# A change to a kernel

A Trainium2 kernel in Tile. Each change is traced through the code before it is run; then its result is given, and at the end why.

## The inputs

From the reference program:

~~~python
D_MODEL = 1024
BATCH = 1
SEQ = 256
DEPTH = 1
GRID_W = 64
CTX_LEN = 256
HEAD_DIM = 64
KV_HEADS = 2
A_HEADS = 8
B_HEADS = 8
GROUP = A_HEADS // KV_HEADS
Q_BLOCK = 128
WINDOW = 128
BAND = Q_BLOCK + 2 * WINDOW
ROPE_HALF = HEAD_DIM // 2
ROPE_THETA = 10000.0
N_EXPERTS = 32
TOP_K = 4
D_EXPERT = D_MODEL
SWIGLU_ALPHA = 1.702
SWIGLU_LIMIT = 7.0
RMS_EPS = 1e-6
ATTN_SCALE = HEAD_DIM ** -0.5
NEG_INF = -1e30
KV_W = KV_HEADS * HEAD_DIM
Q_A = A_HEADS * HEAD_DIM
Q_B = B_HEADS * HEAD_DIM
KV_COLS = 4 * KV_W
IN_COLS = KV_COLS + Q_A + Q_B + 2 * D_MODEL
kernel_name = 'hybrid_gated_gqa_window_moe_dit_block'
_drawn_inputs = setup_inputs
def setup_inputs(seed: int = 0) -> dict:
    key = jax.random.key(seed)
    ks = jax.random.split(key, 22)
    L, D = DEPTH, D_MODEL
    def nrm(k, shape, scale):
        return jax.random.normal(k, shape, jnp.float32) * scale
    return {
        'x': nrm(ks[0], (BATCH, SEQ, D), 1.0),
        'c': nrm(ks[1], (BATCH, D), 1.0),
        'ctx': nrm(ks[2], (BATCH, CTX_LEN, D), 1.0),
        'c_ctx': nrm(ks[3], (D,), 1.0),
        'w_mod': nrm(ks[4], (L, D, 6 * D), 0.5 * D ** -0.5),
        'b_mod': nrm(ks[5], (L, 6 * D), 0.01),
        'norm1_g': 1.0 + nrm(ks[6], (L, D), 0.02),
        'norm2_g': 1.0 + nrm(ks[7], (L, D), 0.02),
        'w_in': nrm(ks[8], (L, D, IN_COLS), D ** -0.5),
        'q_norm_g': 1.0 + nrm(ks[9], (L, HEAD_DIM), 0.02),
        'k_norm_g': 1.0 + nrm(ks[10], (L, HEAD_DIM), 0.02),
        'sink': nrm(ks[11], (L, B_HEADS), 0.5),
        'w_br_a': nrm(ks[12], (L, Q_A, D), Q_A ** -0.5),
        'w_br_b': nrm(ks[13], (L, Q_B, D), Q_B ** -0.5),
        'w_o': nrm(ks[14], (L, D, D), D ** -0.5),
        'w_router': nrm(ks[15], (L, D, N_EXPERTS), D ** -0.5),
        'b_router': nrm(ks[16], (L, N_EXPERTS), 0.01),
        'w_e1': nrm(ks[17], (L, N_EXPERTS, D, 2 * D_EXPERT), D ** -0.5),
        'b_e1': nrm(ks[18], (L, N_EXPERTS, 2 * D_EXPERT), 0.01),
        'w_e2': nrm(ks[19], (L, N_EXPERTS, D_EXPERT, D), D_EXPERT ** -0.5),
        'b_e2': nrm(ks[20], (L, N_EXPERTS, D), 0.01),
        'final_g': 1.0 + nrm(ks[21], (D,), 0.02),
    }
def setup_inputs(seed=0):
    import zlib
    import numpy as np
    out = dict(_drawn_inputs(seed))
    spreads = {}
    factors = {'ctx': 2.775,
     'b_mod': 3.109,
     'norm1_g': 8.0,
     'norm2_g': 3.688,
     'q_norm_g': 8.0,
     'k_norm_g': 8.0,
     'sink': 8.0,
     'b_router': 4.85,
     'b_e1': 23.485,
     'b_e2': 64.0,
     'final_g': 7.346}
    for name, (base, spread) in spreads.items():
        noise = np.random.default_rng([zlib.crc32(name.encode()), seed]).standard_normal(out[name].shape)
        drawn = base * np.exp(spread * noise) if base else spread * noise
        out[name] = __import__('jax').numpy.asarray(drawn.astype(out[name].dtype))
    for name, factor in factors.items():
        out[name] = (out[name] * factor).astype(out[name].dtype)
    return out
~~~

## The kernel

This version passes the check below. Parts that the changes do not touch are left out, as marked.

~~~python
from contextlib import ExitStack
import concourse.bass as bass
import concourse.tile as tile
from concourse import mybir
from concourse._compat import with_exitstack
F32 = mybir.dt.float32
F32R = mybir.dt.float32r
BF16 = mybir.dt.bfloat16
I32 = mybir.dt.int32
AF = mybir.ActivationFunctionType
ALU = mybir.AluOpType
AX = mybir.AxisListType
PSUM = bass.MemoryType.PSUM
DRAM = bass.MemoryType.DRAM
NE = 32
CAP = 64
EPS = 1e-6
ALPHA = 1.702
LIMIT = 7.0
BIG = 1024.0
LOW = -3.0e38
N_RING_A = 6
N_RING_B = 8
C_ID, C_IOTA, C_BD, C_BD2, C_TRI, C_COS, C_SIN, C_MK, C_END = 0, 128, 192, 320, 322, 450, 706, 962, 1218
C_KEEP = 192
V_CC, V_N1G, V_N2G, V_QG, V_BM, V_END = 0, 16, 24, 32, 36, 84
@with_exitstack
def tile_dit_block(ctx: ExitStack, tc: tile.TileContext, xcT, consts, small, rows,
# ... lines 29 to 31 left out
    per = ctx.enter_context(tc.tile_pool(name="per", bufs=1))
    ring_a = ctx.enter_context(tc.tile_pool(name="ring_a", bufs=N_RING_A))
    dram = ctx.enter_context(tc.tile_pool(name="dram", bufs=1, space=DRAM))
    late = ExitStack()
    pieces = []
    for i in range(8):
        pieces.append(("mod0", i, w_mod[0, i]))
    for i in (2, 3, 0, 1, 4, 5):
        pieces.append(("in", i, w_in[i]))
    for u in range(8):
        pieces.append(("in", 6 + u, w_in[6 + u]))
# ... lines 43 to 49 left out
    for e in range(NE):
        for k in range(8):
            pieces.append(("w1", (e, k), w1[e, k]))
        for k in range(4):
            pieces.append(("w2", (e, k), w2[e, k]))
    state = {"next": 0, "a": N_RING_A, "b": 0, "ring_b": None}
    held = {}
    def pump():
        while state["next"] < len(pieces) and (state["a"] or state["b"]):
            kind, idx, src = pieces[state["next"]]
            which = "a" if state["a"] else "b"
            pool = ring_a if which == "a" else state["ring_b"]
            t = pool.tile([128, 2048], F32, name="ring_" + which, tag="ring_" + which)
            nc.sync.dma_start(out=t, in_=src)
            held[kind, idx] = (t, which)
            state[which] -= 1
            state["next"] += 1
    def take(kind, idx):
        return held[kind, idx][0]
    def done(kind, idx):
        state[held.pop((kind, idx))[1]] += 1
        pump()
    fr = ExitStack()
    f1 = fr.enter_context(tc.tile_pool(name="f1", bufs=1))
    ps1 = fr.enter_context(tc.tile_pool(name="ps1", bufs=1, space=PSUM))
    sm = per.tile([128, V_END], F32, name="sm")
    nc.scalar.dma_start(out=sm, in_=small)
    xn = []
    for i in range(2):
        t = f1.tile([128, 4, 512], F32, name="xn", tag="p", bufs=2)
        nc.sync.dma_start(out=t, in_=xcT[:, 4 * i:4 * i + 4, :])
        xn.append(t)
    keep = per.tile([128, C_KEEP], F32, name="keep")
    nc.scalar.dma_start(out=keep, in_=consts[:, 0:C_KEEP])
    cst = f1.tile([128, C_END - C_KEEP], F32, name="cst")
    nc.scalar.dma_start(out=cst, in_=consts[:, C_KEEP:C_END])
    pump()
    sinkb = f1.tile([128, 8], F32, name="sinkb")
    nc.scalar.dma_start(out=sinkb, in_=rows[0:1, 0:8].to_broadcast([128, 8]))
    bmr = f1.tile([128, 512], F32, name="bmr")
# ... lines 90 to 93 left out
    def const(c, n):
        return cst[:, c - C_KEEP:c - C_KEEP + n]
    ones = per.tile([128, 128], F32, name="ones")
    nc.vector.memset(ones, 1.0)
    ones_b = per.tile([128, 128], BF16, name="ones_b")
    nc.vector.memset(ones_b, 1.0)
    eps = per.tile([128, 1], F32, name="eps")
    nc.vector.memset(eps, EPS)
    tri = per.tile([128, 128], BF16, name="tri")
    id_b = f1.tile([128, 128], BF16, name="id_b")
    mk_b = f1.tile([128, 2, 128], BF16, name="mk_b")
    bd, bd2 = const(C_BD, 128), const(C_BD2, 2)
    cos, sin = const(C_COS, 256), const(C_SIN, 256)
    junk = per.tile([128, 1], F32, name="junk")
    cc = sm[:, V_CC:V_CC + 16].rearrange("p (k r) -> p k r", r=2)
    th = f1.tile([128, 8, 2], F32, name="th")
    nc.scalar.activation(out=th, in_=cc, func=AF.Tanh, scale=0.5)
    cmod = f1.tile([128, 8, 32], F32, name="cmod")
# ... lines 112 to 118 left out
    for nm, col in (("q", 0), ("k", 2)):
        tb = f1.tile([128, 2, 256], F32, name="rope_" + nm)
        nc.gpsimd.tensor_scalar(out=tb[:, 0, :], in0=cos, scalar1=sm[:, V_QG + col:V_QG + col + 1],
                                scalar2=None, op0=ALU.mult)
        nc.gpsimd.tensor_scalar(out=tb[:, 1, :], in0=sin, scalar1=sm[:, V_QG + col + 1:V_QG + col + 2],
                                scalar2=None, op0=ALU.mult)
        rope[nm] = (tb[:, 0, :], tb[:, 1, :])
    rope["b"] = (cos, sin)
    nsink = f1.tile([128, 8], F32, name="nsink")
    nc.vector.tensor_scalar(out=nsink, in0=sinkb, scalar1=-1.0, scalar2=None, op0=ALU.mult)
    ssp = ps1.tile([128, 512], F32, name="ssp", tag="y")
    for k in range(8):
        sq = f1.tile([128, 512], F32, name="sq", tag="t2", bufs=3)
        v = xn[k // 4][:, k % 4, :]
        if k % 2:
            nc.vector.tensor_tensor(out=sq, in0=v, in1=v, op=ALU.mult)
        else:
            nc.scalar.activation(out=sq, in_=v, func=AF.Square)
        nc.tensor.matmul(ssp, ones, sq, start=(k == 0), stop=(k == 7))
    rinv = f1.tile([128, 512], F32, name="rinv", tag="t2", bufs=3)
    nc.scalar.activation(out=rinv, in_=ssp, func=AF.Sqrt, bias=eps, scale=1.0 / 1024)
    nc.vector.reciprocal(rinv, rinv)
    for k in range(8):
        v = xn[k // 4][:, k % 4, :]
        (nc.gpsimd if k >= 6 else nc.vector).tensor_tensor(out=v, in0=v, in1=rinv, op=ALU.mult)
    mod_ps, modc = {}, {}
    def mod_step(g, k):
        if k == 0:
            mod_ps[g] = ps1.tile([128, 512], F32, name="mod", tag="mod")
        w = take(f"mod{g}", k)
        for j in range(4):
            nc.tensor.matmul(mod_ps[g][32 * j:32 * j + 32, :], cmod[:, k, :], w[:, 512 * j:512 * j + 512],
                             start=(k == 0), stop=(k == 7))
        done(f"mod{g}", k)
    def mod_turn(g, n_r):
        msb = f1.tile([128, 512], F32, name="msb", tag="t2", bufs=3)
        nc.vector.tensor_copy(msb, mod_ps[g])
        mtp = ps1.tile([128, 4, 128], F32, name="mtp", tag="tp")
        for b in range(4):
            nc.tensor.transpose(mtp[:, b, :], msb[:, 128 * b:128 * b + 128], ident)
        modc[g] = per.tile([128, n_r, 16], F32, name=f"modc{g}")
        bmv = sm[:, V_BM + 16 * g:V_BM + 16 * g + 16].rearrange("p (j b) -> p b j", j=4)
        mtv = mtp.rearrange("p b (j r) -> p b j r", j=4)
        for r in range(n_r):
            nc.vector.tensor_tensor(out=modc[g][:, r, :].rearrange("p (j b) -> p b j", j=4),
                                    in0=mtv[:, :, :, r], in1=bmv, op=ALU.add)
        return msb
    for k in range(8):
        mod_step(0, k)
    mod_turn(0, 2)
    mod0 = modc[0]
    a1 = f1.tile([128, 2, 8], F32, name="a1")
    for r in range(2):
        nc.vector.scalar_tensor_tensor(out=a1[:, r, :], in0=mod0[:, r, 8:16], scalar=1.0,
                                       in1=sm[:, V_N1G:V_N1G + 8], op0=ALU.add, op1=ALU.mult)
    h_hi = [f1.tile([128, 8, 256], F32R, name="hx_hi"), f1.tile([128, 8, 256], F32R, name="hc_hi", tag="hc", bufs=2)]
    h_lo = [f1.tile([128, 8, 256], F32R, name="hx_lo"), f1.tile([128, 8, 256], F32R, name="hc_lo", tag="hc", bufs=2)]
    def modulate(r):
        for k in range(8):
            v = xn[k // 4][:, k % 4, 256 * r:256 * r + 256]
            nc.scalar.activation(out=h_hi[r][:, k, :], in_=v, func=AF.Identity, bias=mod0[:, r, k:k + 1],
                                 scale=a1[:, r, k:k + 1])
            nc.vector.tensor_scalar(out=v, in0=v, scalar1=a1[:, r, k:k + 1], scalar2=mod0[:, r, k:k + 1],
                                    op0=ALU.mult, op1=ALU.add)
            nc.vector.tensor_tensor(out=h_lo[r][:, k, :], in0=v, in1=h_hi[r][:, k, :].bitcast(F32),
                                    op=ALU.subtract)
    n_split = [0]
    def split(pool, src):
        n = n_split[0]
        n_split[0] += 1
        hi = pool.tile([128, 1024], F32R, name="whi", bufs=2)
        lo = pool.tile([128, 1024], F32R, name="wlo", bufs=2)
        nc.scalar.copy(out=hi, in_=src)
        (nc.vector if n % 4 == 3 else nc.gpsimd).tensor_tensor(out=lo, in0=src, in1=hi.bitcast(F32),
                                                               op=ALU.subtract)
        return hi, lo
    def mm3(ps, lt, rt, start, stop):
        nc.tensor.matmul(ps, lt[0], rt[0], start=start, stop=False)
        nc.tensor.matmul(ps, lt[0], rt[1], start=False, stop=False)
        nc.tensor.matmul(ps, lt[1], rt[0], start=False, stop=stop)
    halves = []
    for i in (2, 3, 0, 1, 4, 5, 6, 7, 8, 9, 10, 11, 12, 13):
        halves += [(i, 0), (i, 1)]
    parts = {}
    def prep(n):
        if n < len(halves):
            i, b = halves[n]
            parts[i, b] = split(f1, take("in", i)[:, 1024 * b:1024 * b + 1024])
            if b:
                done("in", i)
    def proj(i, b, rs, ps=None):
        n = halves.index((i, b))
        prep(n + 1)
        w = [t.rearrange("p (k c) -> p k c", k=8) for t in parts.pop((i, b))]
        if ps is None:
            ps = ps1.tile([128, 512], F32, name="mm", tag="mm", bufs=2)
        for r in rs:
            for k in range(8):
                mm3(ps[:, 256 * r:256 * r + 256], [t[:, k, :] for t in w],
                    (h_hi[r][:, k, :], h_lo[r][:, k, :]), k == 0, k == 7)
        return ps
    shuf = [(i + 16) % 32 for i in range(32)]
    Q = f1.tile([128, 8, 2, 256], F32R, name="Q")
    K = f1.tile([128, 2, 2, 2, 512], F32R, name="K")
    vt = f1.tile([128, 4, 256], F32, name="vt")
    ssq = ps1.tile([128, 2, 8], F32, name="ssq", tag="y")
    LO, HI = slice(0, 64), slice(64, 128)
    def rotate(dst, src, nm):
        c, s = rope[nm]
        sh = f1.tile([128, 256], F32, name="sh", tag="t1", bufs=3)
        nc.vector.stream_shuffle(out=sh, in_=src, mask=shuf)
        nc.vector.tensor_tensor(out=dst, in0=src, in1=c, op=ALU.mult)
        nc.gpsimd.tensor_tensor(out=sh, in0=sh, in1=s, op=ALU.mult)
        nc.vector.tensor_tensor(out=dst, in0=dst, in1=sh, op=ALU.add)
    sq_pend = []
    def flush_sq():
        while sq_pend:
            c, sq = sq_pend.pop(0)
            for qt in range(2):
                nc.tensor.matmul(ssq[:, qt, 2 * c:2 * c + 2], sq[:, 128 * qt:128 * qt + 128], bd2,
                                 start=True, stop=True)
    def q_chunk(i, b):
        c = 2 * (i - 2) + b
        ps = proj(i, b, (0,))
        flush_sq()
        if c < 4:
            sq = f1.tile([128, 256], F32, name="sqq", tag="t1", bufs=3)
            nc.scalar.activation(out=sq, in_=ps[:, 0:256], func=AF.Square)
            sq_pend.append((c, sq))
        q = f1.tile([128, 256], F32, name="q", tag="t1", bufs=3)
        rotate(q, ps[:, 0:256], "q" if c < 4 else "b")
        nc.scalar.copy(out=Q[LO, c, 0, :], in_=q[LO])
        nc.scalar.copy(out=Q[HI, c, 1, :], in_=q[HI])
        nc.vector.tensor_tensor(out=Q[HI, c, 0, :], in0=q[LO], in1=Q[LO, c, 0, :].bitcast(F32), op=ALU.subtract)
        nc.vector.tensor_tensor(out=Q[LO, c, 1, :], in0=q[HI], in1=Q[HI, c, 1, :].bitcast(F32), op=ALU.subtract)
    def k_parts(br, k):
        for kv, own, other in ((0, LO, HI), (1, HI, LO)):
            nc.scalar.copy(out=K[own, br, kv, 0, :], in_=k[own])
            nc.vector.tensor_copy(K[other, br, kv, 0, :], k[own])
            nc.vector.tensor_tensor(out=K[own, br, kv, 1, :], in0=k[own],
                                    in1=K[own, br, kv, 0, :].bitcast(F32), op=ALU.subtract)
            nc.gpsimd.tensor_copy(K[other, br, kv, 1, :], K[own, br, kv, 1, :])
    prep(0)
    modulate(0)
    for i in (2, 3):
        for b in range(2):
            q_chunk(i, b)
            if i == 2 and b == 0:
                modulate(1)
    ka = proj(0, 0, (0, 1))
    flush_sq()
    sqk = f1.tile([128, 512], F32, name="sqk", tag="t2", bufs=3)
    nc.scalar.activation(out=sqk, in_=ka, func=AF.Square)
    kb = proj(0, 1, (0, 1))
    ssk = ps1.tile([128, 512], F32, name="ssk", tag="s", bufs=3)
    nc.tensor.matmul(ssk, bd, sqk, start=True, stop=True)
    rs = f1.tile([128, 2, 8], F32, name="rs")
    nc.scalar.activation(out=rs, in_=ssq, func=AF.Sqrt, bias=eps, scale=1.0 / 64)
    rk = f1.tile([128, 512], F32, name="rk", tag="t2", bufs=3)
    nc.scalar.activation(out=rk, in_=ssk, func=AF.Sqrt, bias=eps, scale=1.0 / 64)
    nc.vector.reciprocal(rs, rs)
    nrs = f1.tile([128, 2, 8], F32, name="nrs")
    nc.vector.tensor_scalar(out=nrs, in0=rs, scalar1=-0.125, scalar2=None, op0=ALU.mult)
    nc.vector.tensor_scalar(out=rs, in0=rs, scalar1=0.125, scalar2=None, op0=ALU.mult)
    nc.vector.reciprocal(rk, rk)
    kn = f1.tile([128, 512], F32, name="kn", tag="t2", bufs=3)
    nc.vector.tensor_tensor(out=kn, in0=ka, in1=rk, op=ALU.mult)
    kr = f1.tile([128, 512], F32, name="kr", tag="t2", bufs=3)
    rotate(kr[:, 0:256], kn[:, 0:256], "k")
    nc.vector.tensor_scalar(out=kr[:, 256:512], in0=kn[:, 256:512],
                            scalar1=sm[:, V_QG + 2:V_QG + 3], scalar2=None, op0=ALU.mult)
    k_parts(0, kr)
    kr = f1.tile([128, 512], F32, name="kr", tag="t2", bufs=3)
    rotate(kr[:, 0:256], kb[:, 0:256], "b")
    nc.scalar.copy(out=kr[:, 256:512], in_=kb[:, 256:512])
    k_parts(1, kr)
    vps = [ps1.tile([128, 512], F32, name="vps", tag="mm" if t % 2 else "s", bufs=2 if t % 2 else 3)
           for t in range(4)]
    for b in range(2):
        prep(halves.index((1, b)) + 1)
        w = [t.rearrange("p (k c) -> p k c", k=4) for t in parts.pop((1, b))]
        for t in range(4):
            r, o = t // 2, 128 * (t % 2)
            for kk in range(4):
                k = 4 * b + kk
                mm3(vps[t][:, 0:256], (h_hi[r][:, k, o:o + 128], h_lo[r][:, k, o:o + 128]),
                    (w[0][:, kk, :], w[1][:, kk, :]), k == 0, k == 7)
    for t in range(4):
        nc.scalar.copy(out=vt[:, t, :], in_=vps[t][:, 0:256])
    for i in (4, 5):
        for b in range(2):
            q_chunk(i, b)
    tanh = [per.tile([128, 4, 256], F32, name=f"tanh{i}", tag="t4", bufs=4) for i in range(4)]
    y_hi = per.tile([128, 8, 256], F32R, name="y_hi", tag="y8", bufs=2)
    y_lo = per.tile([128, 8, 256], F32R, name="y_lo", tag="y8", bufs=2)
    P_t, PT_t = {}, {}
    def scores(u, i):
        qt, kv = divmod(i, 2)
        br, c = divmod(u, 4)
        if i == 0:
            P_t[u] = f1.tile([128, 4, 512], F32, name="P", tag="p", bufs=2)
        ps = ps1.tile([128, 512], F32, name="s", tag="s", bufs=3)
        q = Q[:, u, kv, 128 * qt:128 * qt + 128]
        nc.tensor.matmul(ps, q, K[:, br, kv, 0, :], start=True, stop=False)
        nc.tensor.matmul(ps, q, K[:, br, kv, 1, :], start=False, stop=(br == 0))
        if br:
            o = 128 * (1 - qt)
            nc.tensor.matmul(ps[:, o:o + 128], id_b, mk_b[:, qt, :], start=False, stop=True)
        st = f1.tile([128, 4], F32, name="st", tag="st", bufs=8)
        nc.vector.reduce_max(st[:, 0:1], ps, axis=AX.X)
        p = P_t[u][:, i, :]
        if br == 0:
            col = 2 * c + kv
            nc.vector.tensor_tensor(out=st[:, 1:2], in0=st[:, 0:1], in1=nrs[:, qt, col:col + 1], op=ALU.mult)
            nc.scalar.activation(out=p, in_=ps, func=AF.Exp, bias=st[:, 1:2],
                                 scale=rs[:, qt, col:col + 1], accum_out=st[:, 2:3])
        else:
            h = 4 * kv + c
            nc.vector.tensor_scalar(out=st[:, 1:2], in0=st[:, 0:1], scalar1=-0.125,
                                    scalar2=nsink[:, h:h + 1], op0=ALU.mult, op1=ALU.min)
            nc.scalar.activation(out=p, in_=ps, func=AF.Exp, bias=st[:, 1:2], scale=0.125,
                                 accum_out=st[:, 2:3])
            nc.scalar.activation(out=st[:, 3:4], in_=sinkb[:, h:h + 1], func=AF.Exp, bias=st[:, 1:2])
            nc.vector.tensor_tensor(out=st[:, 2:3], in0=st[:, 2:3], in1=st[:, 3:4], op=ALU.add)
        nc.vector.reciprocal(st[:, 2:3], st[:, 2:3])
        nc.vector.tensor_scalar(out=p, in0=p, scalar1=st[:, 2:3], scalar2=None, op0=ALU.mult)
    def turn(u, i):
        qt, kv = divmod(i, 2)
        if i == 0:
            PT_t[u] = f1.tile([128, 2, 4, 256], F32, name="PT", tag="hc", bufs=2)
        p = P_t[u][:, i, :]
        tp = ps1.tile([128, 4, 128], F32, name="tp", tag="tp")
        for kc in range(4):
            nc.tensor.transpose(tp[:, kc, :], p[:, 128 * kc:128 * kc + 128], ident)
        dst = PT_t[u][:, kv, :, 128 * qt:128 * qt + 128]
        if i % 2:
            nc.vector.tensor_copy(dst, tp)
        else:
            nc.scalar.copy(out=dst, in_=tp)
    def weigh(u):
        br = u // 4
        y = ps1.tile([128, 256], F32, name="y", tag="y")
        for kc in range(4):
            for kv in range(2):
                nc.tensor.matmul(y[64 * kv:64 * kv + 64, :],
                                 vt[:, kc, 128 * br + 64 * kv:128 * br + 64 * kv + 64],
                                 PT_t[u][:, kv, kc, :], start=(kc == 0), stop=(kc == 3))
        nc.scalar.copy(out=y_hi[:, u, :], in_=y)
        nc.vector.tensor_tensor(out=y_lo[:, u, :], in0=y, in1=y_hi[:, u, :].bitcast(F32), op=ALU.subtract)
    def gate(u, b):
        m = 2 * u + b
        ps = proj(6 + u, b, (0,))
        nc.scalar.activation(out=tanh[m // 4][:, m % 4, :], in_=ps[:, 0:256], func=AF.Tanh, scale=0.5)
    g2_dram = dram.tile([1, 1024], F32, name="g2_dram")
    for i in range(4):
        scores(0, i)
    for u in range(8):
        for i in range(4):
            if u < 7 and i < 2:
                scores(u + 1, i)
            if i % 2 == 0:
                gate(u, i // 2)
            turn(u, i)
            if u < 7 and i >= 2:
                scores(u + 1, i)
        g = 1 + u // 4
        for j in range(2):
            mod_step(g, 2 * (u % 4) + j)
        if u % 4 == 3:
            msb = mod_turn(g, 1)
            if g == 2:
                nc.vector.tensor_tensor(out=msb[HI], in0=msb[HI], in1=bmr[HI], op=ALU.add)
                for j in range(2):
                    nc.gpsimd.dma_start(out=g2_dram[0:1, 512 * j:512 * j + 512],
                                        in_=msb[64 + 32 * j:65 + 32 * j, :])
        weigh(u)
    nc.scalar.activation(out=junk, in_=eps, func=AF.Sqrt)
    fr.close()
    ring_b = late.enter_context(tc.tile_pool(name="ring_b", bufs=N_RING_B))
    state["ring_b"], state["b"] = ring_b, N_RING_B
    moe = late.enter_context(tc.tile_pool(name="moe", bufs=1))
    mid = ExitStack()
    ps2 = mid.enter_context(tc.tile_pool(name="ps2", bufs=2, space=PSUM))
    x1T = moe.tile([128, 8, 256], F32, name="x1T", tag="x1")
    nc.scalar.dma_start(out=x1T, in_=xcT[:, :, 0:256])
    wr = moe.tile([128, 8, 32], F32, name="wr")
    nc.scalar.dma_start(out=wr, in_=w_r)
    brb = moe.tile([128, 32], F32, name="brb")
    nc.scalar.dma_start(out=brb, in_=rows[0:1, 32:64].to_broadcast([128, 32]))
    pump()
    g2 = moe.tile([128, 1024], F32, name="g2")
    nc.gpsimd.dma_start(out=g2, in_=g2_dram[0:1, :].to_broadcast([128, 1024]))
    be1 = moe.tile([128, 512], F32, name="be1")
    nc.scalar.dma_start(out=be1, in_=b1)
    g1h = moe.tile([128, 8], F32, name="g1h")
    nc.vector.tensor_scalar(out=g1h, in0=modc[1][:, 0, 0:8], scalar1=0.5, scalar2=None, op0=ALU.mult)
    sh2 = modc[1][:, 0, 8:16]
    a2 = moe.tile([128, 8], F32, name="a2")
    nc.vector.scalar_tensor_tensor(out=a2, in0=modc[2][:, 0, 0:8], scalar=1.0, in1=sm[:, V_N2G:V_N2G + 8],
                                   op0=ALU.add, op1=ALU.mult)
    m_hi = moe.tile([128, 8, 256], F32R, name="m_hi", tag="m8", bufs=2)
    m_lo = moe.tile([128, 8, 256], F32R, name="m_lo", tag="m8", bufs=2)
    halves2 = [("br", i, b) for i in range(4) for b in range(2)] + [("wo", i, b) for i in range(4) for b in range(2)]
    def prep2(n):
        if n < len(halves2):
            kind, i, b = halves2[n]
            parts[kind, i, b] = split(moe, take(kind, i)[:, 1024 * b:1024 * b + 1024])
            if b:
                done(kind, i)
    prep2(0)
    for i in range(4):
        t = []
        for br in range(2):
            prep2(2 * i + br + 1)
            w = [v.rearrange("p (k c) -> p k c", k=4) for v in parts.pop(("br", i, br))]
            for mm in range(2):
                m = 2 * i + mm
                ps = ps2.tile([128, 512], F32, name="br", tag="ab"[mm])
                for k in range(4):
                    mm3(ps[:, 0:256], [v[:, k, 128 * mm:128 * mm + 128] for v in w],
                        (y_hi[:, 4 * br + k, :], y_lo[:, 4 * br + k, :]), k == 0, k == 3)
                g = 8 * br + m
                d = moe.tile([128, 256], F32, name="mt", tag="mt", bufs=4)
                nc.vector.scalar_tensor_tensor(out=d, in0=tanh[g // 4][:, g % 4, :], scalar=1.0,
                                               in1=ps[:, 0:256], op0=ALU.add, op1=ALU.mult)
                t.append(d)
        for mm in range(2):
            m = 2 * i + mm
            nc.vector.tensor_tensor(out=t[mm], in0=t[mm], in1=t[2 + mm], op=ALU.add)
            nc.scalar.copy(out=m_hi[:, m, :], in_=t[mm])
            nc.vector.tensor_tensor(out=m_lo[:, m, :], in0=t[mm], in1=m_hi[:, m, :].bitcast(F32), op=ALU.subtract)
    z = per.tile([128, 2, 1024], F32, name="z", tag="y8", bufs=2)
    acc = per.tile([128, 2, 1024], F32, name="acc", tag="y8", bufs=2)
    rl = ps2.tile([128, 512], F32, name="rl", tag="rl", bufs=1)
    rt = moe.tile([128, 2], F32, name="rt")
    mask = moe.tile([128, 2, 32], F32, name="mask")
    mask_b = moe.tile([128, 2, 32], BF16, name="mask_b")
    comb = moe.tile([128, 2, 32], F32, name="comb")
    rankm = moe.tile([128, 2, 32], F32, name="rankm")
    lb = moe.tile([128, 32], F32, name="lb")
    def stats(m, zt, sq):
        tp = ps2.tile([128, 4, 128], F32, name="tz", tag="tp", bufs=2)
        for tb in range(2):
            s = slice(128 * tb, 128 * tb + 128)
            nc.tensor.matmul(rl[:, 64 + tb:65 + tb], sq[:, s], ones[:, 0:1], start=(m == 0 and tb == 0),
                             stop=(m == 7), skip_group_check=True)
            nc.tensor.matmul(rl[:, 32 * tb:32 * tb + 32], zt[:, s], wr[:, m, :], start=False, stop=(m == 7),
                             skip_group_check=True)
        for tb in range(2):
            nc.tensor.transpose(tp[:, tb, :], zt[:, 128 * tb:128 * tb + 128], ident)
        nc.scalar.copy(out=z[:, :, 128 * m:128 * m + 128], in_=tp[:, 0:2, :])
    pend = None
    for m in range(8):
# ... lines 472 to 474 left out
        ps = ps2.tile([128, 512], F32, name="o", tag="ab"[m % 2])
# ... lines 476 to 481 left out
        sq = moe.tile([128, 256], F32, name="sq2", tag="mt", bufs=4)
        nc.scalar.activation(out=sq, in_=x1T[:, m, :], func=AF.Square)
        zt = moe.tile([128, 256], F32, name="zt", tag="mt", bufs=4)
        nc.vector.tensor_scalar(out=zt, in0=x1T[:, m, :], scalar1=a2[:, m:m + 1], scalar2=None, op0=ALU.mult)
        pend = (m, zt, sq)
        if m == 1:
            lp = ps2.tile([128, 512], F32, name="lp", tag="x", bufs=1)
# ... lines 489 to 493 left out
    be2 = moe.tile([32, 1024], F32, name="be2", tag="whi", bufs=2)
# ... lines 495 to 498 left out
    lg = moe.tile([128, 2, 40], F32, name="lg")
    rp = moe.tile([128, 2, 40], F32, name="rp")
    m8 = moe.tile([128, 2, 8], F32, name="top8")
    nm = moe.tile([128, 2, 2], F32, name="nm")
# ... lines 503 to 514 left out
    rk2 = ps2.tile([128, 512], F32, name="rk2", tag="x", bufs=1)
    cp = ps2.tile([128, 512], F32, name="cp", tag="rl", bufs=1)
# ... lines 517 to 523 left out
    XT, YY, TT, SS = {}, {}, {}, {}
    def pick(p):
        S = moe.tile([128, 2, 128], F32, name="S", tag="S", bufs=2)
        for tb in range(2):
            for j in range(2):
                e = 2 * p + j
                nc.vector.tensor_scalar(out=S[:, tb, 64 * j:64 * j + 64], in0=iota,
                                        scalar1=rankm[:, tb, e:e + 1], scalar2=rt[:, tb:tb + 1],
                                        op0=ALU.is_equal, op1=ALU.mult)
        SS[p] = S
# ... lines 534 to 537 left out
    cmax = moe.tile([128, 1], F32, name="cmax")
    cint = moe.tile([128, 1], I32, name="cint")
# ... lines 540 to 542 left out
    ps3 = late.enter_context(tc.tile_pool(name="ps3", bufs=1, space=PSUM))
    def gather(p):
        S = SS.pop(p)
        XT[p] = per.tile([128, 8, 128], F32, name="XT", tag="t4", bufs=4)
        for h in range(2):
            xp = ps3.tile([128, 4, 128], F32, name="xg", tag="xg", bufs=2)
# ... lines 549 to 556 left out
    def spread(p):
        sw = moe.tile([128, 2, 128], F32, name="SW", tag="SW", bufs=1)
# ... lines 559 to 564 left out
        tp = ps3.tile([128, 4, 128], F32, name="tq", tag="tp")
        for tb in range(2):
            nc.tensor.transpose(tp[:, tb, :], sw[:, tb, :], ident)
        TT[p] = moe.tile([128, 2, 128], F32, name="TT", tag="TT", bufs=2)
        nc.scalar.copy(out=TT[p], in_=tp[:, 0:2, :])
    TMP = {}
    def gemm1(e):
        p, j = divmod(e, 2)
        u = ps3.tile([128, 2, 512], F32, name="u", tag="u")
# ... lines 574 to 585 left out
        t = moe.tile([128, 4, 512], F32, name="tmp", tag="m8", bufs=2)
# ... lines 587 to 595 left out
    def act_turn(e):
        t = TMP.pop(e)
        tp = ps3.tile([128, 4, 128], F32, name="ta", tag="tp")
        for b in range(4):
            nc.tensor.transpose(tp[:, b, :], t[:, 0, 128 * b:128 * b + 128], ident)
        aT = t[:, 3, :].rearrange("p (b s) -> p b s", b=4)
        nc.scalar.copy(out=aT, in_=tp)
        return aT
    def gemm2(e, aT):
        p, j = divmod(e, 2)
        y = ps3.tile([128, 512], F32, name="y", tag="y")
        if j == 0:
            YY[p] = per.tile([128, 1024], F32, name="YY", tag="t4", bufs=4)
# ... lines 609 to 620 left out
    def scatter(p):
        XT.pop(p)
        t, y = TT.pop(p), YY.pop(p)
        for tb in range(2):
            for h in range(2):
                s = slice(512 * h, 512 * h + 512)
                sp = ps3.tile([128, 512], F32, name="sp", tag="sp", bufs=2)
                nc.tensor.matmul(sp, t[:, tb, :], y[:, s], start=True, stop=True)
                nc.vector.tensor_tensor(out=acc[:, tb, s], in0=acc[:, tb, s], in1=sp, op=ALU.add)
    def settle():
# ... lines 631 to 638 left out
        ctp = ps3.tile([128, 512], F32, name="ctp", tag="tp")
        combT = moe.tile([32, 256], F32, name="combT")
# ... lines 641 to 643 left out
        for tb in range(2):
            for h in range(2):
                s = slice(512 * h, 512 * h + 512)
                tp = ps3.tile([128, 4, 128], F32, name="tx", tag="sp", bufs=2)
# ... lines 648 to 650 left out
                bp = ps3.tile([128, 512], F32, name="bp", tag="xg", bufs=2)
                nc.tensor.matmul(bp, combT[:, 128 * tb:128 * tb + 128], be2[:, s], start=True, stop=True)
                t = moe.tile([128, 512], F32, name="bt", tag="wlo", bufs=2)
# ... lines 654 to 671 left out
    fg = moe.tile([128, 1024], F32, name="fg", tag="x1")
# ... lines 673 to 676 left out
    with tc.If(cnt > CAP):
        over = moe.tile([128, 2, 32], F32, name="over")
        od = dram.tile([2, 32, 128], F32, name="od")
# ... lines 680 to 685 left out
        def ring(w):
            n = "ring_" + w
            return (ring_a if w == "a" else ring_b).tile([128, 2048], F32, name=n, tag=n)
        h2T = ring("a").rearrange("p (k t) -> p k t", k=8)
        for tb in range(2):
            nc.vector.tensor_scalar(out=z[:, tb, :], in0=z[:, tb, :], scalar1=rt[:, tb:tb + 1], scalar2=None,
                                    op0=ALU.mult)
            for k in range(8):
                tp = ps3.tile([128, 4, 128], F32, name="th", tag="tp")
                nc.tensor.transpose(tp[:, 0, :], z[:, tb, 128 * k:128 * k + 128], ident)
                nc.vector.tensor_scalar(out=h2T[:, k, 128 * tb:128 * tb + 128], in0=tp[:, 0, :],
                                        scalar1=sh2[:, k:k + 1], scalar2=None, op0=ALU.add)
        def body(e):
            ws = []
            for k in range(8):
                w = ring("b")
                nc.sync.dma_start(out=w, in_=w1[bass.ds(e, 1), k].rearrange("e p n -> (e p) n"))
                ws.append(w)
            vs = []
            for k in range(4):
                w = ring("a")
                nc.sync.dma_start(out=w, in_=w2[bass.ds(e, 1), k].rearrange("e p n -> (e p) n"))
                vs.append(w.rearrange("p (k c) -> p k c", k=2))
            cv = moe.tile([128, 2], F32, name="cv")
            for tb in range(2):
                nc.sync.dma_start(out=cv[:, tb:tb + 1], in_=od[tb][bass.ds(e, 1)].rearrange("e t -> t e"))
            bb = ring("a")
            bsrc = b1.rearrange("(e c) n -> e (c n)", c=4)
            nc.sync.dma_start(out=bb, in_=bsrc[bass.ds(e, 1)].to_broadcast([128, 2048]))
            for tb in range(2):
                aT = per.tile([128, 8, 128], F32, name="ATd", tag="t4", bufs=4)
                for ch in range(4):
                    u = ps3.tile([128, 512], F32, name="ud", tag="xg", bufs=2)
# ... lines 719 to 721 left out
                    t = moe.tile([128, 4, 512], F32, name="tmp", tag="m8", bufs=2)
                    ub, a = t[:, 0, :], t[:, 1, :]
                    nc.vector.tensor_tensor(out=ub, in0=u, in1=bb[:, 512 * ch:512 * ch + 512], op=ALU.add)
                    nc.vector.tensor_scalar(out=ub[:, 0:256], in0=ub[:, 0:256], scalar1=LIMIT, scalar2=None,
                                            op0=ALU.min)
                    nc.scalar.activation(out=a[:, 0:256], in_=ub[:, 0:256], func=AF.Sigmoid, scale=ALPHA)
                    nc.vector.tensor_scalar(out=ub[:, 256:512], in0=ub[:, 256:512], scalar1=LIMIT, scalar2=-LIMIT,
                                            op0=ALU.min, op1=ALU.max)
# ... lines 730 to 732 left out
                    tp = ps3.tile([128, 4, 128], F32, name="td", tag="tp")
                    for b in range(2):
                        nc.tensor.transpose(tp[:, b, :], a[:, 256 + 128 * b:384 + 128 * b], ident)
                    nc.scalar.copy(out=aT[:, 2 * ch:2 * ch + 2, :], in_=tp[:, 0:2, :])
                for h in range(2):
                    s = slice(512 * h, 512 * h + 512)
                    y = ps3.tile([128, 512], F32, name="yd", tag="sp", bufs=2)
                    for k in range(8):
                        nc.tensor.matmul(y, aT[:, k, :], vs[k // 2][:, k % 2, s], start=(k == 0), stop=(k == 7))
                    t = moe.tile([128, 512], F32, name="bt", tag="wlo", bufs=2)
# ... lines 743 to 747 left out
    fin = moe.tile([128, 2, 4], F32, name="fin")
    for tb in range(2):
        res = per.tile([128, 1024], F32, name="res", tag="t4", bufs=4)
# ... lines 751 to 776 left out
def _pack(a):
# ... lines 778 to 788 left out
    small[:, V_QG:V_QG + 4] = np.stack([np.tile(v, 2) for v in (qg, qg[swap], kg, kg[swap])], 1)
# ... lines 790 to 820 left out
_ORDER = ["xcT", "consts", "small", "rows", "w_mod", "w_in", "w_br", "w_o", "w_r",
          "w1", "b1", "w2", "b2"]
def kernel(**inputs):
    import concourse.bacc as bacc
    from concourse.bass_utils import run_bass_kernel_spmd
    arrays = _pack(inputs)
    nc = bacc.Bacc("TRN2", target_bir_lowering=False, num_devices=1)
    args = [nc.dram_tensor(n, arrays[n].shape, F32, kind="ExternalInput").ap() for n in _ORDER]
    args.append(nc.dram_tensor("out", (256, 1024), F32, kind="ExternalOutput").ap())
    with tile.TileContext(nc) as tc:
        tile_dit_block(tc, *args)
    r = run_bass_kernel_spmd(nc, [arrays], core_ids=[0])
    return r.results[0]["out"].reshape(1, 256, 1024)
~~~

## The check

Each version is built for the chip and then run in the instruction-level simulator with its race detector on. The run must end, and the outputs must be finite and agree with the reference within bounds. A version can fail by a data race, a semaphore race, a deadlock, NaN or inf, wrong values, a read of memory that it has not written, or a refusal by the build. The simulator fills memory that was never written with NaN and refuses most reads of bytes that still belong to an earlier tile. Tile gives a tile its slot at its first write; tiles of one tag take their slots in the order in which the code first writes them, while other ready work may be reordered; a deadlock over slots is found when the kernel is built. The race detector takes semaphore waits and drains, with what follows from them, as order. Queue order serves between TensorE's matmuls and transposes, except in the row-tile case below; on another engine it does not order a compute instruction's write after an earlier compute instruction's read, whatever the distance. It also counts as data races, when nothing orders them, two engines on one PSUM bank and 32-partition quadrant, reads included; two matmuls from different row tiles of one tiling mode into one bank and quadrant; and two Pool instructions in which different Q7 cores both read or both write the same 16 partitions, the cores being counted from each operand's start partition. A wait on an engine's compute instruction covers its earlier compute instructions. Most reads of SBUF or PSUM bytes last written under another tensor's name are refused, padding included.

## Change 1, to the kernel above

~~~diff
--- before.py
+++ after.py
@@ -19,8 +19,8 @@
 LIMIT = 7.0
 BIG = 1024.0
 LOW = -3.0e38
-N_RING_A = 6
-N_RING_B = 8
+N_RING_A = 5
+N_RING_B = 9
 C_ID, C_IOTA, C_BD, C_BD2, C_TRI, C_COS, C_SIN, C_MK, C_END = 0, 128, 192, 320, 322, 450, 706, 962, 1218
 C_KEEP = 192
 V_CC, V_N1G, V_N2G, V_QG, V_BM, V_END = 0, 16, 24, 32, 36, 84
@@ -36,7 +36,7 @@
     pieces = []
     for i in range(8):
         pieces.append(("mod0", i, w_mod[0, i]))
-    for i in (2, 3, 0, 1, 4, 5):
+    for i in (2, 3, 0, 4, 5, 1):
         pieces.append(("in", i, w_in[i]))
     for u in range(8):
         pieces.append(("in", 6 + u, w_in[6 + u]))
@@ -150,10 +150,12 @@
             nc.tensor.matmul(mod_ps[g][32 * j:32 * j + 32, :], cmod[:, k, :], w[:, 512 * j:512 * j + 512],
                              start=(k == 0), stop=(k == 7))
         done(f"mod{g}", k)
-    def mod_turn(g, n_r):
+    def mod_copy(g):
         msb = f1.tile([128, 512], F32, name="msb", tag="t2", bufs=3)
         nc.vector.tensor_copy(msb, mod_ps[g])
-        mtp = ps1.tile([128, 4, 128], F32, name="mtp", tag="tp")
+        return msb
+    def mod_turn(g, n_r, msb):
+        mtp = ps1.tile([128, 4, 128], F32, name="mtp", tag="tp", bufs=2)
         for b in range(4):
             nc.tensor.transpose(mtp[:, b, :], msb[:, 128 * b:128 * b + 128], ident)
         modc[g] = per.tile([128, n_r, 16], F32, name=f"modc{g}")
@@ -162,10 +164,9 @@
         for r in range(n_r):
             nc.vector.tensor_tensor(out=modc[g][:, r, :].rearrange("p (j b) -> p b j", j=4),
                                     in0=mtv[:, :, :, r], in1=bmv, op=ALU.add)
-        return msb
     for k in range(8):
         mod_step(0, k)
-    mod_turn(0, 2)
+    mod_turn(0, 2, mod_copy(0))
     mod0 = modc[0]
     a1 = f1.tile([128, 2, 8], F32, name="a1")
     for r in range(2):
@@ -173,8 +174,8 @@
                                        in1=sm[:, V_N1G:V_N1G + 8], op0=ALU.add, op1=ALU.mult)
     h_hi = [f1.tile([128, 8, 256], F32R, name="hx_hi"), f1.tile([128, 8, 256], F32R, name="hc_hi", tag="hc", bufs=2)]
     h_lo = [f1.tile([128, 8, 256], F32R, name="hx_lo"), f1.tile([128, 8, 256], F32R, name="hc_lo", tag="hc", bufs=2)]
-    def modulate(r):
-        for k in range(8):
+    def modulate(r, ks):
+        for k in ks:
             v = xn[k // 4][:, k % 4, 256 * r:256 * r + 256]
             nc.scalar.activation(out=h_hi[r][:, k, :], in_=v, func=AF.Identity, bias=mod0[:, r, k:k + 1],
                                  scale=a1[:, r, k:k + 1])
@@ -183,13 +184,13 @@
             nc.vector.tensor_tensor(out=h_lo[r][:, k, :], in0=v, in1=h_hi[r][:, k, :].bitcast(F32),
                                     op=ALU.subtract)
     n_split = [0]
-    def split(pool, src):
+    def split(pool, src, nb, share):
         n = n_split[0]
         n_split[0] += 1
-        hi = pool.tile([128, 1024], F32R, name="whi", bufs=2)
-        lo = pool.tile([128, 1024], F32R, name="wlo", bufs=2)
+        hi = pool.tile([128, 1024], F32R, name="whi", bufs=nb)
+        lo = pool.tile([128, 1024], F32R, name="wlo", bufs=nb)
         nc.scalar.copy(out=hi, in_=src)
-        (nc.vector if n % 4 == 3 else nc.gpsimd).tensor_tensor(out=lo, in0=src, in1=hi.bitcast(F32),
+        (nc.vector if n % share == share - 1 else nc.gpsimd).tensor_tensor(out=lo, in0=src, in1=hi.bitcast(F32),
                                                                op=ALU.subtract)
         return hi, lo
     def mm3(ps, lt, rt, start, stop):
@@ -197,13 +198,13 @@
         nc.tensor.matmul(ps, lt[0], rt[1], start=False, stop=False)
         nc.tensor.matmul(ps, lt[1], rt[0], start=False, stop=stop)
     halves = []
-    for i in (2, 3, 0, 1, 4, 5, 6, 7, 8, 9, 10, 11, 12, 13):
+    for i in (2, 3, 0, 4, 5, 1, 6, 7, 8, 9, 10, 11, 12, 13):
         halves += [(i, 0), (i, 1)]
     parts = {}
     def prep(n):
         if n < len(halves):
             i, b = halves[n]
-            parts[i, b] = split(f1, take("in", i)[:, 1024 * b:1024 * b + 1024])
+            parts[i, b] = split(f1, take("in", i)[:, 1024 * b:1024 * b + 1024], 3, 4)
             if b:
                 done("in", i)
     def proj(i, b, rs, ps=None):
@@ -258,56 +259,6 @@
             nc.vector.tensor_tensor(out=K[own, br, kv, 1, :], in0=k[own],
                                     in1=K[own, br, kv, 0, :].bitcast(F32), op=ALU.subtract)
             nc.gpsimd.tensor_copy(K[other, br, kv, 1, :], K[own, br, kv, 1, :])
-    prep(0)
-    modulate(0)
-    for i in (2, 3):
-        for b in range(2):
-            q_chunk(i, b)
-            if i == 2 and b == 0:
-                modulate(1)
-    ka = proj(0, 0, (0, 1))
-    flush_sq()
-    sqk = f1.tile([128, 512], F32, name="sqk", tag="t2", bufs=3)
-    nc.scalar.activation(out=sqk, in_=ka, func=AF.Square)
-    kb = proj(0, 1, (0, 1))
-    ssk = ps1.tile([128, 512], F32, name="ssk", tag="s", bufs=3)
-    nc.tensor.matmul(ssk, bd, sqk, start=True, stop=True)
-    rs = f1.tile([128, 2, 8], F32, name="rs")
-    nc.scalar.activation(out=rs, in_=ssq, func=AF.Sqrt, bias=eps, scale=1.0 / 64)
-    rk = f1.tile([128, 512], F32, name="rk", tag="t2", bufs=3)
-    nc.scalar.activation(out=rk, in_=ssk, func=AF.Sqrt, bias=eps, scale=1.0 / 64)
-    nc.vector.reciprocal(rs, rs)
-    nrs = f1.tile([128, 2, 8], F32, name="nrs")
-    nc.vector.tensor_scalar(out=nrs, in0=rs, scalar1=-0.125, scalar2=None, op0=ALU.mult)
-    nc.vector.tensor_scalar(out=rs, in0=rs, scalar1=0.125, scalar2=None, op0=ALU.mult)
-    nc.vector.reciprocal(rk, rk)
-    kn = f1.tile([128, 512], F32, name="kn", tag="t2", bufs=3)
-    nc.vector.tensor_tensor(out=kn, in0=ka, in1=rk, op=ALU.mult)
-    kr = f1.tile([128, 512], F32, name="kr", tag="t2", bufs=3)
-    rotate(kr[:, 0:256], kn[:, 0:256], "k")
-    nc.vector.tensor_scalar(out=kr[:, 256:512], in0=kn[:, 256:512],
-                            scalar1=sm[:, V_QG + 2:V_QG + 3], scalar2=None, op0=ALU.mult)
-    k_parts(0, kr)
-    kr = f1.tile([128, 512], F32, name="kr", tag="t2", bufs=3)
-    rotate(kr[:, 0:256], kb[:, 0:256], "b")
-    nc.scalar.copy(out=kr[:, 256:512], in_=kb[:, 256:512])
-    k_parts(1, kr)
-    vps = [ps1.tile([128, 512], F32, name="vps", tag="mm" if t % 2 else "s", bufs=2 if t % 2 else 3)
-           for t in range(4)]
-    for b in range(2):
-        prep(halves.index((1, b)) + 1)
-        w = [t.rearrange("p (k c) -> p k c", k=4) for t in parts.pop((1, b))]
-        for t in range(4):
-            r, o = t // 2, 128 * (t % 2)
-            for kk in range(4):
-                k = 4 * b + kk
-                mm3(vps[t][:, 0:256], (h_hi[r][:, k, o:o + 128], h_lo[r][:, k, o:o + 128]),
-                    (w[0][:, kk, :], w[1][:, kk, :]), k == 0, k == 7)
-    for t in range(4):
-        nc.scalar.copy(out=vt[:, t, :], in_=vps[t][:, 0:256])
-    for i in (4, 5):
-        for b in range(2):
-            q_chunk(i, b)
     tanh = [per.tile([128, 4, 256], F32, name=f"tanh{i}", tag="t4", bufs=4) for i in range(4)]
     y_hi = per.tile([128, 8, 256], F32R, name="y_hi", tag="y8", bufs=2)
     y_lo = per.tile([128, 8, 256], F32R, name="y_lo", tag="y8", bufs=2)
@@ -317,7 +268,7 @@
         br, c = divmod(u, 4)
         if i == 0:
             P_t[u] = f1.tile([128, 4, 512], F32, name="P", tag="p", bufs=2)
-        ps = ps1.tile([128, 512], F32, name="s", tag="s", bufs=3)
+        ps = ps1.tile([128, 512], F32, name="s", tag="s", bufs=2)
         q = Q[:, u, kv, 128 * qt:128 * qt + 128]
         nc.tensor.matmul(ps, q, K[:, br, kv, 0, :], start=True, stop=False)
         nc.tensor.matmul(ps, q, K[:, br, kv, 1, :], start=False, stop=(br == 0))
@@ -347,7 +298,7 @@
         if i == 0:
             PT_t[u] = f1.tile([128, 2, 4, 256], F32, name="PT", tag="hc", bufs=2)
         p = P_t[u][:, i, :]
-        tp = ps1.tile([128, 4, 128], F32, name="tp", tag="tp")
+        tp = ps1.tile([128, 4, 128], F32, name="tp", tag="tp", bufs=2)
         for kc in range(4):
             nc.tensor.transpose(tp[:, kc, :], p[:, 128 * kc:128 * kc + 128], ident)
         dst = PT_t[u][:, kv, :, 128 * qt:128 * qt + 128]
@@ -369,8 +320,59 @@
         m = 2 * u + b
         ps = proj(6 + u, b, (0,))
         nc.scalar.activation(out=tanh[m // 4][:, m % 4, :], in_=ps[:, 0:256], func=AF.Tanh, scale=0.5)
+    prep(0)
+    modulate(0, range(8))
+    for i in (2, 3):
+        for b in range(2):
+            q_chunk(i, b)
+            j = 2 * (i - 2) + b
+            modulate(1, range(2 * j, 2 * j + 2))
+    ka = proj(0, 0, (0, 1), ps1.tile([128, 512], F32, name="ka", tag="s", bufs=2))
+    flush_sq()
+    sqk = f1.tile([128, 512], F32, name="sqk", tag="t2", bufs=3)
+    nc.scalar.activation(out=sqk, in_=ka, func=AF.Square)
+    ssk = ps1.tile([128, 512], F32, name="ssk", tag="tp", bufs=2)
+    kb = proj(0, 1, (0, 1), ps1.tile([128, 512], F32, name="kb", tag="s", bufs=2))
+    nc.tensor.matmul(ssk, bd, sqk, start=True, stop=True)
+    rs = f1.tile([128, 2, 8], F32, name="rs")
+    nc.scalar.activation(out=rs, in_=ssq, func=AF.Sqrt, bias=eps, scale=1.0 / 64)
+    rk = f1.tile([128, 512], F32, name="rk", tag="t2", bufs=3)
+    nc.scalar.activation(out=rk, in_=ssk, func=AF.Sqrt, bias=eps, scale=1.0 / 64)
+    nc.vector.reciprocal(rs, rs)
+    nrs = f1.tile([128, 2, 8], F32, name="nrs")
+    nc.vector.tensor_scalar(out=nrs, in0=rs, scalar1=-0.125, scalar2=None, op0=ALU.mult)
+    nc.vector.tensor_scalar(out=rs, in0=rs, scalar1=0.125, scalar2=None, op0=ALU.mult)
+    nc.vector.reciprocal(rk, rk)
+    kn = f1.tile([128, 512], F32, name="kn", tag="t2", bufs=3)
+    nc.vector.tensor_tensor(out=kn, in0=ka, in1=rk, op=ALU.mult)
+    kr = f1.tile([128, 512], F32, name="kr", tag="t2", bufs=3)
+    rotate(kr[:, 0:256], kn[:, 0:256], "k")
+    nc.vector.tensor_scalar(out=kr[:, 256:512], in0=kn[:, 256:512],
+                            scalar1=sm[:, V_QG + 2:V_QG + 3], scalar2=None, op0=ALU.mult)
+    k_parts(0, kr)
+    kr = f1.tile([128, 512], F32, name="kr", tag="t2", bufs=3)
+    rotate(kr[:, 0:256], kb[:, 0:256], "b")
+    nc.scalar.copy(out=kr[:, 256:512], in_=kb[:, 256:512])
+    k_parts(1, kr)
+    for i in (4, 5):
+        for b in range(2):
+            q_chunk(i, b)
+    for i in range(2):
+        scores(0, i)
+    vps = [ps1.tile([128, 512], F32, name="vps", tag="mm" if t % 2 else "tp", bufs=2) for t in range(4)]
+    for b in range(2):
+        prep(halves.index((1, b)) + 1)
+        w = [t.rearrange("p (k c) -> p k c", k=4) for t in parts.pop((1, b))]
+        for t in range(4):
+            r, o = t // 2, 128 * (t % 2)
+            for kk in range(4):
+                k = 4 * b + kk
+                mm3(vps[t][:, 0:256], (h_hi[r][:, k, o:o + 128], h_lo[r][:, k, o:o + 128]),
+                    (w[0][:, kk, :], w[1][:, kk, :]), k == 0, k == 7)
+    for t in range(4):
+        nc.scalar.copy(out=vt[:, t, :], in_=vps[t][:, 0:256])
     g2_dram = dram.tile([1, 1024], F32, name="g2_dram")
-    for i in range(4):
+    for i in range(2, 4):
         scores(0, i)
     for u in range(8):
         for i in range(4):
@@ -385,13 +387,16 @@
         for j in range(2):
             mod_step(g, 2 * (u % 4) + j)
         if u % 4 == 3:
-            msb = mod_turn(g, 1)
+            msb = mod_copy(g)
+            weigh(u)
+            mod_turn(g, 1, msb)
             if g == 2:
                 nc.vector.tensor_tensor(out=msb[HI], in0=msb[HI], in1=bmr[HI], op=ALU.add)
                 for j in range(2):
                     nc.gpsimd.dma_start(out=g2_dram[0:1, 512 * j:512 * j + 512],
                                         in_=msb[64 + 32 * j:65 + 32 * j, :])
-        weigh(u)
+        else:
+            weigh(u)
     nc.scalar.activation(out=junk, in_=eps, func=AF.Sqrt)
     fr.close()
     ring_b = late.enter_context(tc.tile_pool(name="ring_b", bufs=N_RING_B))
@@ -422,7 +427,7 @@
     def prep2(n):
         if n < len(halves2):
             kind, i, b = halves2[n]
-            parts[kind, i, b] = split(moe, take(kind, i)[:, 1024 * b:1024 * b + 1024])
+            parts[kind, i, b] = split(moe, take(kind, i)[:, 1024 * b:1024 * b + 1024], 2, 2)
             if b:
                 done(kind, i)
     prep2(0)
@@ -709,7 +714,7 @@
             cv = moe.tile([128, 2], F32, name="cv")
             for tb in range(2):
                 nc.sync.dma_start(out=cv[:, tb:tb + 1], in_=od[tb][bass.ds(e, 1)].rearrange("e t -> t e"))
-            bb = ring("a")
+            bb = ring("b")
             bsrc = b1.rearrange("(e c) n -> e (c n)", c=4)
             nc.sync.dma_start(out=bb, in_=bsrc[bass.ds(e, 1)].to_broadcast([128, 2048]))
             for tb in range(2):
~~~

### Trace

Step 1. Hunks in order.
- Constants: `N_RING_A` 6→5, `N_RING_B` 8→9; tiles of 2048 fp32, 8 KiB per partition.
- `pieces`: w_in piece 1 moves behind 4 and 5.
- `mod_turn` splits into `mod_copy` (tag t2) and `mod_turn(g, n_r, msb)`; PSUM tag tp becomes bufs=2.
- `modulate(r, ks)` takes a range of k.
- `split(pool, src, nb, share)`: whi/wlo bufs and the Vector share become parameters; `halves` reordered; `prep` passes 3, 4.
- The prologue moves below `gate`; `scores` drops tag s to 2, `turn` takes tp with 2; ka and kb move to tag s, ssk to tp, vps to tp/mm; V work follows chunks 4, 5 and `scores(0, 0..1)`.
- The u loop puts `weigh(u)` between copy and turn when u%4 is 3.
- `prep2` passes 2, 2; `bb` moves to `ring("b")`.
- Partly left out: `_constants`, `_pack`, `body`, `gather`, `gemm1`, `gemm2`, `settle`, `spread`, and part of the piece list; nothing is inferred about their unseen lines.

Step 2. SBUF space. In the first phase ring_a loses 8 KiB, while whi and wlo each gain one 4 KiB slot: 8192 − 8192 = 0. In the second phase ring_a loses 8 KiB and ring_b gains 8 KiB, with moe's whi/wlo still at 2, so be2 (tag whi, bufs=2) and bt (tag wlo, bufs=2) agree. The footprint does not change.

Step 3. PSUM banks of ps1. Before: y 1, mod 1, tp 1, mm 2, s 3, which is 8. After: y 1, mod 1, tp 2, mm 2, s 2, again 8, the bank count the Trainium skill gives per partition. Every printed use of tp (`mtp`, `ssk`, `tp`, even `vps`) says bufs=2, as does every use of s. Fits.

Step 4. Does `take` always find its key with five slots? First `pump()` holds mod0 0..4. The eight `done("mod0", k)` leave in 2, 3, 0, 4, 5 held, so `prep(0)` finds in 2. Halves run (2,0),(2,1),(3,0)...(0,1),(4,0)...(5,1),(1,0),(1,1),(6,0), the order of the pieces. `proj(0,1)` preps (4,0). `proj(5,1)` preps (1,0), and in 5 was released one call earlier. In the V loop b=0 preps (1,1) and releases in 1; b=1 preps (6,0), which gate(0,0) pops. In the u loop, where the mod pieces sit in the list is in a left-out line; if two follow each in piece, gate(u,1) needs those two plus in 7+u, three of five. The printed lines show no shortage.

Step 5. whi/wlo with three slots. `prep(n+1)` precedes the matmuls of half n, so two pairs are live and a third is spare. `parts.pop` keys match each consumer, including (1,0) and (1,1) with the k=4 view. `n % share == share - 1` with 4 is the old test; with 2 it sends odd n to Vector, a legal SBUF two-input subtract starting at partition 0 in both inputs. Nothing fails.

Step 6. `modulate(1, range(2*j, 2*j + 2))` with j = 2*(i−2)+b: (2,0) gives k 0,1; (2,1) gives 2,3; (3,0) gives 4,5; (3,1) gives 6,7. All of h_hi[1] and h_lo[1] is written before `proj(0, 0, (0, 1))` reads r=1. Each v slice is columns 256..511, apart from the r=0 half rewritten in place. No unwritten read.

Step 7. Tag s with two slots: ka, kb, scores(0,0), scores(0,1), scores(0,2)... ka is last read by `kn`, kb by `rotate` and `nc.scalar.copy(out=kr[:, 256:512], in_=kb...)`, all written before scores(0,0). Could kb wait on something behind itself? It needs only the second slot, free from the start. scores(0,2) needs the scores(0,0) bank, released by its `reduce_max` and Exp, neither dependent on later work. No cycle.

Step 8. Tag tp: mtp for mod0, ssk, vps[0], vps[2], then the turn tiles. ssk is allocated before kb but first written after it; it goes to ACT's `rk`. vps[0] and vps[2] fill both slots through the V loop, in which nothing else writes tp. Tag mm: vps[1] and vps[3] take both slots once q_chunk(5,0) and (5,1) are consumed; the V loop calls `prep`, not `proj`, so no mm tile is demanded while they are open. The copies to `vt` precede gate(0,0) and turn(0,0). Four banks hold four groups, each started at k==0 only, so no `first_mm` clears another group's bits.

Step 9. Early scores. scores(0,0) reads Q[:,0], K[:,0], rs and nrs. Both halves of Q chunk 0 are written in q_chunk(2,0); `k_parts(0, kr)` writes own and other partitions for both kv and both parts; rs is scaled and nrs formed above. The closure name `rs` is assigned before the call, and `proj`'s parameter of that name is local.

Step 10. P now takes its tag p slot before V is computed. The slot belongs to xn, whose last readers are the modulate(1) calls, not the V matmuls; V reads h tiles. PT, tag hc, does displace hc_hi/hc_lo, but turn(0,0) still follows the V loop. Tag t1 and t2 sequences keep their order: sqk, rk, kn, kr, kr; the first kr can have sqk's slot after the ssk matmul. ssq is complete before `rs`: chunk 3's pending square is flushed after ka.

Step 11. Mod tail. At u=3 and 7, `mod_copy` fills msb, `weigh` touches only y, y_hi, y_lo, vt and PT, then the transposes read msb. For g=2 the in-place add on msb[HI] follows the transposes as a tracked write after read, then two DMAs read rows 64 and 96. modc[1], modc[2] are read only after the loop. Tag mod's sole bank is read by the copy before u=4 restarts it.

Step 12. Overflow branch. Ring a: h2T plus four vs is five; ring b: eight w1 tiles plus bb is nine. Both exactly fit the new counts, and bb is written after the eight in program order, so no slot is awaited by its own holder.

Step 13. Pool neighbours. Splits, rotate multiplies and k_parts copies are reordered; where they reuse slots, Tile orders them by release. In k_parts the copies read and write different K regions per kv, and no other Pool instruction reads K.

Step 14. Forecast: no fault was reached. The riskiest new access is the vps accumulation in tp and mm banks while scores are in flight; it closes because only `prep` is called inside the V loop and `nc.scalar.copy(out=vt[:, t, :], ...)` precedes any turn or gate. The residual risk is a slot cycle through left-out lines. The version should pass.

Verdict before the run: it passes the check (chance of passing: 89 in 100).

### Result

The version passed the check.

## Why change 1 passed

A near version deadlocked:

~~~text
DeadlockException: Deadlock detected!
Tile ring_a_6756 (needed by I-6757, InstDMACopy from kernel.py::719) is waiting for a slot of tag 'ring_a' (without tag= or offset=, a tile's tag is its name) of pool 'ring_a' (bufs=5); all of that tag's slots are held by ring_a_6666, ring_a_6745, ring_a_6747, ring_a_6749, ring_a_6751.
If the tiles on a line above must be live at the same time, raise bufs= for their tag or give some of them another tag.
  line 835, in kernel: with tile.TileContext(nc) as tc:
~~~

From that version to this one:

~~~diff
--- before.py
+++ after.py
@@ -715,5 +715,5 @@
             for tb in range(2):
                 nc.sync.dma_start(out=cv[:, tb:tb + 1], in_=od[tb][bass.ds(e, 1)].rearrange("e t -> t e"))
-            bb = ring("a")
+            bb = ring("b")
             bsrc = b1.rearrange("(e c) n -> e (c n)", c=4)
             nc.sync.dma_start(out=bb, in_=bsrc[bass.ds(e, 1)].to_broadcast([128, 2048]))
~~~

The tightest place is the overflow branch. Lowering `N_RING_A` from 6 to 5 takes away the slot that `bb` used there. In the new version ring a holds `h2T`, which is written before `body`, and the four `vs` tiles: 1 + 4 = 5 of 5. Ring b holds eight `w` tiles and `bb`: 8 + 1 = 9 of `N_RING_B = 9`.

The near version differs in one line, `bb = ring("a")`, which makes six tiles for five slots. Its message says `ring_a_6756` waits while `ring_a_6666`, `ring_a_6745`, `ring_a_6747`, `ring_a_6749` and `ring_a_6751` hold every slot. The waiting instruction is at line 719, which by the diff's line numbers is the DMA that writes `bb`. The names do not say which holder is which; from their order they are likely `h2T` and the four `vs`.

The `vs` slots could not come free first: the matmul reading `vs[k // 2]` needs `aT`, which follows from `ub` through lines that are partly left out, and `ub` is made with `in1=bb`. That `h2T` stays live inside `body` follows from the message's list, since its reader is left out.

The deciding rule, given by the message, is that tiles live together need as many slots of their tag. `bb = ring("b")` keeps it, and the branch is built whether or not `cnt > CAP` holds at run time. The old kernel held 1 + 4 + 1 = 6 of 6.

On a chip. No chip run of this version is shown, and a pass in the simulator leaves that open.

The trace in hindsight. The forecast was right. Step 12 decided it: five tiles in ring a, nine in ring b, both exact fits, and the near version's message confirms that a sixth ring a tile cannot be placed. Step 14 named the `vps` accumulation as the riskiest access, while the nearest break was in `bb`; its reasons for `vps` still hold, and step 12 had already closed the other. Step 4 left open where the mod pieces for g 1 and 2 sit in the list, and step 14 a slot cycle through left-out lines; the finished build and run settle both for the simulator. Step 12 counted `h2T` and the `vs` as held throughout `body`, and rested on the left-out lines drawing no further tile from either ring.

To carry over. When slots move from one ring to another, count the tiles held together in every place that draws on each ring, conditional branches included, against the new `bufs`, and check that no holder's release depends on the tile that still waits.
